# A change to a kernel

A Trainium2 kernel in raw Bass. Each change is traced through the code before it is run; then its result is given, and at the end why.

## The inputs

From the reference program:

~~~python
D_MODEL = 1024
BATCH = 1
SEQ = 512
DEPTH = 1
CHUNK = 64
SB_BLOCK = 128
SB_HEADS = 8
SB_HEAD_DIM = 64
SB_WIDTH = SB_HEADS * SB_HEAD_DIM
RET_HEADS = 8
RET_QK_DIM = 64
RET_V_DIM = 128
RET_QK_WIDTH = RET_HEADS * RET_QK_DIM
RET_V_WIDTH = RET_HEADS * RET_V_DIM
IN_COLS = 3 * SB_WIDTH + 2 * RET_QK_WIDTH + 2 * RET_V_WIDTH
N_BRANCHES = 2
ROPE_BASE = 10000.0
N_GROUPS = 4
EXPERTS_PER_GROUP = 4
N_EXPERTS = N_GROUPS * EXPERTS_PER_GROUP
TOP_K_IN_GROUP = 2
D_FF_EXPERT = 512
EPS = 1e-6
HEAD_DIM = 64
MIX_WIDTH = D_MODEL
N_HEADS_A = (MIX_WIDTH // 2) // HEAD_DIM
N_HEADS_B = (MIX_WIDTH // 2) // HEAD_DIM
D_NOPE = HEAD_DIM
D_ROPE = HEAD_DIM // 2
KV_RANK = 2 * HEAD_DIM
V_DIM = HEAD_DIM
IDX_HEADS = 8
IDX_DIM = HEAD_DIM
TOPK_MAX = 256
Q_BLOCK = 128
DILATED_PATTERNS = ((128, 1), (512, 4), (2048, 16))
CROSS_HEADS = 4
CROSS_HEAD_DIM = D_MODEL // CROSS_HEADS
MEM_TOKENS = 256
D_FF = 4 * D_MODEL
ROPE_THETA = 10000.0
NORM_EPS = 1e-6
_drawn_inputs = setup_inputs
def setup_inputs(seed=0):
    out = dict(first_inputs(seed))
    for name, value in second_inputs(seed + 1).items():
        if name != "x":
            out[name + "_2"] = value
    return out
def setup_inputs(seed=0):
    import zlib
    import numpy as np
    out = dict(_drawn_inputs(seed))
    spreads = {}
    factors = {'b_gate': 3.686,
     'ret_norm_g': 3.066,
     'b_group_router': 3.861,
     'b_expert_router': 4.508,
     'norm_mix_g_2': 3.004,
     'kv_norm_g_2': 8.0,
     'norm_cross_g_2': 8.0,
     'norm_mem_g_2': 8.0,
     'norm_mlp_g_2': 9.664,
     'norm_final_g_2': 7.425}
    for name, (base, spread) in spreads.items():
        noise = np.random.default_rng([zlib.crc32(name.encode()), seed]).standard_normal(out[name].shape)
        drawn = base * np.exp(spread * noise) if base else spread * noise
        out[name] = __import__('jax').numpy.asarray(drawn.astype(out[name].dtype))
    for name, factor in factors.items():
        out[name] = (out[name] * factor).astype(out[name].dtype)
    return out
~~~

## The kernel

This version passes the check below. Parts that the changes do not touch are left out, as marked.

~~~python
import numpy as np
import concourse.bass as bass
from concourse import mybir
F32 = mybir.dt.float32
FR = mybir.dt.float32r
I32 = mybir.dt.int32
U32 = mybir.dt.uint32
ACT = mybir.ActivationFunctionType
ALU = mybir.AluOpType
AX = mybir.AxisListType
P = 128
D = 1024
S = 512
KT = D // P
TB = S // P
HEADS = 8
HD = 64
RV = 128
NG, NE = 4, 16
NR = NG + NE
FF = 512
MEM = 256
CH_HEADS, CH_DIM = 4, 256
# ... lines 24 to 27 left out
BIG = 1e30
CHUNK_COLS = 2048
RING = 2
MOE_RING = 12
MOE_AHEAD = 6
MOE_HI = 4
PAIRS = NE // 2
SEG = {512: 0, 384: 512, 128: 896, 256: 1024}
SPAN = 1280
COLS = {}
# ... lines 38 to 51 left out
FIRST_CHUNK, FIRST_TILE = {}, {}
_c = _t = 0
for _name, _n in LAYERS:
    FIRST_CHUNK[_name], FIRST_TILE[_name] = _c, _t
# ... lines 56 to 59 left out
def build(nc, d):
    BASE = 16512
    def at(name, kb, shape, dt=F32):
        return nc.alloc_sbuf_tensor_at(name, shape, dt, offset=BASE + int(kb * 1024))
# ... lines 64 to 70 left out
    y_hi = at("y_hi", 80, [P, KT, S], FR)
    y_lo = at("y_lo", 96, [P, KT, S], FR)
# ... lines 73 to 77 left out
    before = at("before", 130, [P, P])
# ... lines 79 to 85 left out
    psum = nc.alloc_psum_tensor("psum", [P, 8, 512], F32)
    flat = psum[:, :, :].rearrange("p b n -> p (b n)")
# ... lines 88 to 90 left out
    tile_done = sem("tile_done")
    bank_free = sem("bank_free")
# ... lines 93 to 99 left out
    def split_hi(act, c, tiles_before, i=0, ti=0):
        if c >= N_CHUNKS:
            return
        if c >= RING:
            act.wait_ge(tile_done, tiles_before + ti)
        act.wait_ge(raw_landed[c % RING], 16 * (c // RING + 1) + 16 * i)
        act.activation(w_hi[c % RING][:, :], raw[c % RING][:, :], ACT.Copy).then_inc(hi_ready, 1)
# ... lines 107 to 123 left out
    def dense_sync(sp, name, after=None):
# ... lines 125 to 132 left out
    def dense_pool(pool, name, after=None, halves_first=False, splits=2):
# ... lines 134 to 144 left out
    def dense_act(act, name, evac=None, hooks=None, ahead=True, tile_hooks=None, splits=2):
        n, k = turns(name)
        c0, t0, per = FIRST_CHUNK[name], FIRST_TILE[name], per_chunk(name)
        if evac and t0:
            act.wait_ge(bank_free, t0 + 4)
        def body(i):
            for b in range(k):
                for m in range(per if evac else 0):
                    j = per * b + m
                    act.wait_ge(tile_done, t0 + 1 + j + k * per * i)
# ... lines 155 to 167 left out
    def dense_vector(dve, name, evac):
        n, k = turns(name)
        t0, per = FIRST_TILE[name], per_chunk(name)
        assert n == 1 or (k * per) % 4 == 0
        dve.wait_ge(bank_free, t0 + 4)
        def body(i):
            for j in range(k * per):
                evac(dve, i, j, (t0 + j) % 4)
        loop(dve, n, body)
    def three_pass(pe, out, lh, ll, rh, rl, first, last, **more):
        pe.matmul(out, lh, rh, start=first, stop=False, **more)
        pe.matmul(out, lh, rl, start=False, stop=False, **more)
        return pe.matmul(out, ll, rh, start=False, stop=last, **more)
    class Parts:
        def __init__(self, done, first=0):
            self.done, self.first = done, first
# ... lines 184 to 190 stand in the diff
            for b in range(k):
                slot = (c0 + b) % RING
                wh = w_hi[slot][:, :].rearrange("p (m k n) -> p m k n", k=kts, n=P)
# ... lines 194 to 213 stand in the diff
            for i in range(n):
                body(i)
        else:
            loop(pe, n, body)
    def dense_rows(pe, name, ah, al, hooks=None, norm=None):
        c0, t0 = FIRST_CHUNK[name], FIRST_TILE[name]
        for b in range(2):
            slot = (c0 + b) % RING
            wh, wl = (w[slot][:, :].rearrange("p (k n) -> p k n", n=S) for w in (w_hi, w_lo))
            pe.wait_ge(lo_ready, c0 + b + 1)
            for m in range(TB):
                bank = (t0 + m) % 4
                if b == 0:
                    pe.wait_ge(bank_free, t0 + m + 1)
                for k in range(4):
                    kt = 4 * b + k
                    if norm and m == 0:
                        norm.wait_split(pe, kt + 1)
                    mm = three_pass(pe, psum[:, bank, :], ah[:, kt, m * P:(m + 1) * P], al[:, kt, m * P:(m + 1) * P],
                                    wh[:, k, :], wl[:, k, :], kt == 0, kt == KT - 1)
                mm.then_inc(tile_done, 1)
# ... lines 235 to 240 left out
    class Norm:
        def __init__(self, tag, x, gain, temps_kb, n_tok=S, hi=None, lo=None, out=None, bank=0,
                     rstd_kb=None, y_kb=None, sums=True, deferred=False, more_sq=()):
# ... lines 244 to 262 left out
        def wait_split(self, eng, n=KT):
            eng.wait_ge(n_low, self.s + n)
# ... lines 265 to 290 left out
        def act_split(self, act):
            if self.hi is not None:
                for kt in range(KT):
                    act.wait_ge(n_scaled, KT * self.a + kt + 1)
                    act.activation(self.hi[:, kt, :], self.y[kt % 3][:, :], ACT.Copy).then_inc(n_high, 1)
# ... lines 296 to 301 left out
        def add_square(self, dve, kt):
# ... lines 303 to 308 left out
            dve.tensor_tensor(self.sum[:, :], a[:, :], b[:, :], ALU.add).then_inc(n_added, 1)
# ... lines 310 to 347 left out
    steps = {"dve": 0}
# ... lines 349 to 352 left out
    def add_residual(dve, name, norm=None, invert=True):
        t0 = FIRST_TILE[name]
# ... lines 355 to 368 left out
    def residual_act(act, name, norm, root=True, gained=None):
        c0, t0 = FIRST_CHUNK[name], FIRST_TILE[name]
# ... lines 371 to 400 left out
    fills = sem("fills")
# ... lines 402 to 426 left out
    def norm_qkv_vector(dve):
# ... lines 428 to 447 left out
        for kt in range(4):
            x_low(kt)
        first_low(1, hi_ready, lo_ready)
        for kt in range(4, KT):
            x_low(kt)
        for kt in range(1, 5):
            norm1.add_square(dve, kt)
        split_lo(dve, 1)
        for kt in range(5, KT):
# ... lines 457 to 472 left out
        for b in range(2):
            ins = dve.tensor_scalar(hide_r[:, b, :], neg_tri[:, :], BIG, None, ALU.mult)
# ... lines 475 to 490 left out
        for kt in range(4):
# ... lines 492 to 494 left out
        for kt in range(4, KT):
            x_high(kt)
        for kt in range(5):
            norm1.square(act, kt)
        split_hi(act, 1, 0)
        for kt in range(5, KT):
# ... lines 501 to 503 left out
        for kt in range(3):
            norm_high(kt)
        split_hi(act, 3, 4)
        for kt in range(3, KT):
# ... lines 508 to 516 left out
            def wait_split(self, pe, n):
                pe.wait_ge(u_low, n)
                if n == 1:
                    pe.wait_ge(first_low_done, 1)
                if n == 5:
                    pe.wait_ge(lo_ready, 1)
# ... lines 523 to 534 left out
    V_C, V_T = FIRST_CHUNK["ret_v"], FIRST_TILE["ret_v"]
# ... lines 536 to 552 left out
    def sticks_tensor(pe):
        def ret_v_tile(j):
            b, m = j // 4, j % 4
            wh = w_hi[(V_C + b) % RING][:, :].rearrange("p (m k n) -> p m k n", k=KT, n=P)
            wl = w_lo[(V_C + b) % RING][:, :].rearrange("p (m k n) -> p m k n", k=KT, n=P)
# ... lines 558 to 567 left out
        def scores(h):
# ... lines 569 to 587 left out
            pe.matmul(Z[h % 2][:, o:o + P], ident_r[:, :], hide_r[:, 0, :], start=False, stop=True,
                      skip_group_check=True).then_inc(z_done, 1)
# ... lines 590 to 603 left out
        def values(p):
            pe.wait_ge(w_done, 2 * p + 2)
            if p >= 1:
                pe.wait_ge(y_low, p)
            pe.wait_ge(bank_free, V_T + 4 + max(j + 1 for j in SECOND_V if j < UPTO_V[min(2 * p + 1, HEADS - 1)]))
            for j in range(TB):
                o, n = span(j)
                for h in (2 * p, 2 * p + 1):
                    r = HD * (h % 2)
                    mm = pe.matmul(psum[r:r + HD, 6, S - n:S], sb_v[:, j, h * HD:(h + 1) * HD], zw[h % 2][:, o:o + n],
                                   start=(j == 0), stop=(j == TB - 1), skip_group_check=True)
            mm.then_inc(y_done, 1)
# ... lines 616 to 807 left out
    DECAY_AT = (0, 1, 2, 3, 0, 1, 2, 0)
# ... lines 809 to 854 left out
        def values(h):
            if h >= 1:
                pe.wait_ge(rp_done, h + 1)
            if h >= 3:
                pe.wait_ge(rr_done, h - 2)
            for j in range(TB):
                o, n = span(j)
                if h == 0:
                    pe.wait_ge(*((first_block, BLOCKS_COUNTED + j + 1) if j < TB - 1 else (rp_done, 1)))
                mm = pe.matmul(psum[:, 5 + h % 3, S - n:S], ret_v[:, j, h * RV:(h + 1) * RV],
                               prod[h % 3][:, o:o + n], start=(j == 0), stop=(j == TB - 1), skip_group_check=True)
            mm.then_inc(rv_done, 1)
# ... lines 867 to 951 left out
        t0, c0 = FIRST_TILE["ret_g"], FIRST_CHUNK["ret_g"]
# ... lines 953 to 971 left out
        t0, c0 = FIRST_TILE["ret_out"], FIRST_CHUNK["ret_out"]
# ... lines 973 to 981 left out
        t0 = FIRST_TILE["ret_g"]
# ... lines 983 to 997 left out
        t0 = FIRST_TILE["ret_out"]
# ... lines 999 to 1034 left out
    def small(name, shape, dt=F32):
# ... lines 1036 to 1048 left out
    both = small("both", [P, TB, NE])
# ... lines 1050 to 1231 left out
    def route_vector(dve):
# ... lines 1233 to 1243 left out
        for q in range(TB):
            ins = dve.scalar_tensor_tensor(out=lg[:, q, :], in0=psum[:, 6, q * NR:(q + 1) * NR],
# ... lines 1246 to 1255 left out
        for q in range(TB):
            ins = dve.tensor_tensor(ml4[:, q], ml4[:, q], wide(gpen[:, q, :], [P, NG, 4], 2), ALU.add)
# ... lines 1258 to 1269 left out
        for k in range(2):
            ins = dve.tensor_tensor(pick[:, k], psum[:, 6, 0:TB * NE].rearrange("p (q e) -> p q e", e=NE),
                                    eoh[:, k], ALU.mult)
        link(dve, ins)
        for k in range(2):
            ins = dve.tensor_reduce(rank[:, k, :], pick[:, k], AX.X, ALU.add)
# ... lines 1276 to 1288 left out
        for v in range(TB):
            ins = dve.tensor_tensor(list_hot[:, :, v, :], tagged[:, :, :, :].rearrange("p k q e -> p (k q) e"),
# ... lines 1291 to 1453 left out
    def v_mem_tensor(pe, s):
        pe.wait_ge(moe_low, rounds_read[0] * (MOE_RING * PAIRS) + s + 1)
        wh, wl = (t[:, :].rearrange("p (m k n) -> p m k n", k=KT, n=P) for t in (ring_hi[s % MOE_HI], ring_lo[s]))
# ... lines 1457 to 1562 left out
    def combine_vector(dve):
        def add(n):
# ... lines 1565 to 1618 left out
    def combine_scalar(act):
        def gated(q):
            act.wait_ge(yrows_landed[q], 32)
            act.activation(ysum[:, q, :], yrow[0][q][:, :], ACT.Copy, scale=gates2[:, 0, q:q + 1]).then_inc(ys1, 1)
# ... lines 1623 to 1627 left out
        def high(q):
            act.wait_ge(y_scaled, q + 1)
            act.activation(x_hi[:, :, q * P:(q + 1) * P], hy[q % 2][:, :, :], ACT.Copy).then_inc(y_split, 1)
        def v_mem_out(j):
            s, m = j // 2, j % 2
            act.wait_ge(v_done, j + 1)
            act.activation(vc_out[m][:, 256 * s:256 * s + 256], psum[:, 7 * (j % 2), 0:256], ACT.Copy).then_inc(v_read, 1)
# ... lines 1635 to 1663 left out
        act.activation(r12[:, :], psum[:, 7, :], ACT.Copy).then_inc(r12_done, 1)
    def token_sums(pe, q):
        pe.wait_ge(esq_done, q + 1)
        for kt in range(KT):
# ... lines 1668 to 1688 left out
    q_a = at("q_sparse", 144, [P, HEADS, S])
    k_a = at("k_sparse", 160, [P, HEADS, S])
    k_r = at("k_rope", 176, [P, S])
    c_kv = at("c_kv", 90, [P, S])
    w_uv = at("w_uv", 94, [P, HEADS, HD])
    bias = at("kept_bias", 178, [P, SPAN])
    q_b = at("q_b", 183, [P, 4, S])
    k_b = at("k_b", 191, [P, 4, S])
# ... lines 1697 to 1701 left out
    w_uk = at("w_uk", 92, [P, HEADS, HD])
# ... lines 1703 to 1708 left out
    rot2 = Rotary("rot2", (96, 104), [("q_idx", 2, 8), ("q_rope", 1, 16), ("q_b", 2, 8), ("k_b", 2, 8)])
# ... lines 1710 to 1712 left out
    k_own, k_swapped = (at(f"keys_{n}", 191 + 2 * i, [P, S]) for i, n in enumerate(("own", "swapped")))
    KEY_SWAPS = [(0, 32, 32), (32, 0, 32), (HD, HD + 16, 16), (HD + 16, HD, 16)]
    SWAPPED, MOVED = 16 * len(KEY_SWAPS), 16 * len(KEY_SWAPS) + 32
    relu4 = [*relu, kv_rms, kv_rstd]
    kv_squared = sem("proj_kv_squared")
    proj_in, kv_steps, ql_done, \
        ql_read, li_done, li_relu, li_added, li_masked, x1_done, wi_read, wi_turned, wi_ready, k_rotated, k_moved = (
            sem("proj_" + n) for n in (
            "in", "kv_norm_steps", "q_lat", "q_lat_read", "index", "index_relu", "index_added", "index_masked", "residual",
# ... lines 1722 to 1729 stand in the diff
        sp.wait_ge(v_moved, 32)
        sp.dma_start(cos_k[:, :], d["cos_k"]).then_inc(proj_in, 16)
        sp.dma_start(sin_k[:, :], d["sin_k"]).then_inc(proj_in, 16)
        sp.dma_start(w_uk[:, :, :], d["w_uk"]).then_inc(proj_in, 16)
        sp.dma_start(w_uv[:, :, :], d["w_uv"]).then_inc(proj_in, 16)
        sp.dma_start(cos32[:, :], d["cos32"]).then_inc(narrow_in, 16)
        sp.dma_start(sin32[:, :], d["sin32"]).then_inc(narrow_in, 16)
        load_chunk(sp, KEYS_C + 2)
        sp.wait_ge(esq_done, TB)
        sp.wait_ge(xq_low, TB)
        o = SEG[P]
        sp.dma_start(bias[:, o:o + P], d["causal"][:, o:o + P]).then_inc(proj_in, 16)
# ... lines 1742 to 1749 left out
        for name in names:
# ... lines 1751 to 1753 left out
            else:
                if name == "q_b":
                    sp.wait_ge(ql_read, HEADS + 1)
                if name == "v_b":
                    sp.wait_ge(x1_done, KT)
                    sp.wait_ge(tables_done, 4)
                    sp.wait_ge(bank_free, FIRST_TILE["q_rope"] + 4)
                    sp.dma_start(dil_bias[:, :], d["dil_bias"]).then_inc(a_in, 16)
                    rot2.wait(sp, "q_b", 1)
                    rot2.wait(sp, "k_b", 1)
                    for r in (0, HD):
                        home, other = slice(r, r + HD), slice(HD - r, P - r)
                        sp.dma_start(k_other[other, :, :], k_b[home, :, 0:3 * P]).then_inc(a_in, 16)
# ... lines 1767 to 1769 left out
    def project_gpsimd(pool):
# ... lines 1771 to 1778 left out
        pool.tensor_tensor(k_both[0:KEY_ROWS, :], kc_t[0][0:KEY_ROWS, :], kc_t[1][0:KEY_ROWS, :], ALU.add).then_inc(k_rotated, 1)
        dense_pool(pool, "q_idx", after=lambda e, i, b: rot2.pool(e, "q_idx", b))
        pool.wait_ge(xq_low, TB)
        pool.wait_ge(lo_ready, FIRST_CHUNK["q_idx"] + 4)
        n = 2
        for t in (q_a, k_a):
            for rows, odd in ((slice(96, 128), 0), (slice(32, 64), 1)):
                heads = t[rows, :, :].rearrange("p (k c) n -> p k c n", c=2)[:, :, odd]
                pool.memset(heads, 0.0).then_inc(fills, 1)
                n += 1
                pool.wait_ge(fills, n)
# ... lines 1790 to 1793 left out
        for qt in range(1, TB):
            o = SEG[P * (qt + 1)] + P * qt
            pool.wait_ge(li_added, HEADS * qt)
            pool.affine_select(out=bias[:, o:o + P], in_=bias[:, o:o + P], compare_op=ALU.is_ge, fill=-BIG,
                               base=0, pattern=[[-1, P]], channel_multiplier=1).then_inc(li_masked, 1)
        split_lo(pool, FIRST_CHUNK["q_nope"] + 3)
        for name in ("q_rope", "q_b", "k_b"):
            dense_pool(pool, name, after=lambda e, i, b: rot2.pool(e, name, b), halves_first=True)
        dense_pool(pool, "v_b", splits=1)
    def project_scalar(act):
        act.wait_ge(tile_done, KEYS_T + 3)
        act.activation(k_own[0:KEY_ROWS, :], psum[0:KEY_ROWS, (KEYS_T + 1) % 4, :], ACT.Copy).then_inc(wi_read, 1)
        act.activation(wi[96:96 + HEADS, :], psum[96:96 + HEADS, (KEYS_T + 1) % 4, :], ACT.Copy,
                       scale=HEADS ** -0.5 * HD ** -0.5).then_inc(wi_read, 1)
        split_hi(act, KEYS_C + 2, KEYS_T + 3)
        act.wait_ge(bank_free, KEYS_T + 5)
        act.activation(kv_sq[:, :], c_kv[:, :], ACT.Square).then_inc(kv_squared, 1)
        dense_act(act, "q_idx")
        act.wait_ge(kv_steps, KV_SUMMED)
        act.activation(kv_rms[:, :], psum[:, 4, :], ACT.Sqrt, scale=1.0 / P, bias=col("eps")).then_inc(kv_steps, 1)
        act.wait_ge(wi_turned, 1)
        for q in range(TB):
            ins = act.activation(w_eff[:, q, :], psum[:, 5, q * HEADS:(q + 1) * HEADS], ACT.Copy,
# ... lines 1817 to 1822 stand in the diff
            if u >= 4:
# ... lines 1824 to 1833 stand in the diff
            for h in range(odd, HEADS, 2):
                ins = act.activation(k_a[r:r + 32, h, :], src[r:r + 32, :], ACT.Copy)
        ins.then_inc(ql_read, 1)
        for name in ("q_b", "k_b"):
            dense_act(act, name)
        dense_act(act, "v_b", lambda e, i, j, bank: j >= TB and e.activation(
            v_b[:, j - TB, :], psum[:, bank, :], ACT.Copy,
            scale=tok_r12[:, j - TB:j - TB + 1]).then_inc(bank_free, 2), splits=1,
            tile_hooks={5: lambda: act.preload_act_table_set("exp_and_others"), 6: lambda: weigh(act, 0, 0)})
    def project_vector(dve):
        dve.wait_ge(r12_done, 1)
        dve.wait_ge(bank_free, KEYS_T + 4)
        dve.wait_ge(tile_done, KEYS_T + 1)
        dve.tensor_tensor(c_kv[:, :], psum[:, KEYS_T % 4, :], r12[:, :], ALU.mult).then_inc(bank_free, 1)
        dve.wait_ge(proj_in, 80)
        for table in (cos_k, sin_k):
            ins = dve.tensor_tensor(table[:, :], table[:, :], r12[:, :], ALU.mult)
        link(dve, ins)
        dve.wait_ge(tile_done, KEYS_T + 3)
# ... lines 1853 to 1856 left out
        for kt in range(KT // 2):
# ... lines 1858 to 1861 left out
        for kt in range(KT // 2, KT):
# ... lines 1863 to 1870 left out
        for j in range(4):
            t = FIRST_TILE["q_nope"] + j
            dve.wait_ge(tile_done, t + 1)
            dve.tensor_tensor(q_a[0:HD, 2 * j, :], psum[0:HD, t % 4, :], r12[0:HD, :], ALU.mult)
            dve.tensor_tensor(q_a[HD:P, 2 * j + 1, :], psum[HD:P, t % 4, :], r12[HD:P, :], ALU.mult).then_inc(bank_free, 1)
        dve.wait_ge(wi_ready, 1)
        for u, (qt, h, o, n) in enumerate(INDEX):
# ... lines 1878 to 1881 left out
            else:
                dve.wait_ge(li_added, u)
                dve.scalar_tensor_tensor(out=bias[:, o:o + n], in0=relu4[u % 4][:, 0:n],
                                         scalar=w_eff[:, qt, h:h + 1], in1=bias[:, o:o + n],
                                         op0=ALU.mult, op1=ALU.add).then_inc(li_added, 1)
        def keep_eight(qt):
            o, n = SEG[P * (qt + 1)], P * (qt + 1)
            dve.wait_ge(li_masked, qt)
            link(dve, dve.max(top8[:, :], bias[:, o:o + n]))
            link(dve, dve.match_replace(bias[:, o:o + n], top8[:, :], bias[:, o:o + n], -3e38))
        rounds8 = [qt for qt in range(1, TB) for _ in range(TOPK // 8)]
        turns8 = [(12, lambda: rot2.vector(dve, "q_rope", 1, cos=cos32, sin=sin32)),
                  (22, lambda: rot2.vector(dve, "q_b", 1)), (29, lambda: rot2.vector(dve, "q_b", 1, 1)),
                  (35, lambda: rot2.vector(dve, "k_b", 1)), (40, lambda: rot2.vector(dve, "k_b", 1, 1))]
# ... lines 1896 to 1899 left out
            if done == 0:
                dve.wait_ge(tables_done, 4)
            done = upto
            turn()
        for qt in rounds8[done:]:
            keep_eight(qt)
        link(dve, dve.tensor_scalar(bias[:, 0:SEG[P]], bias[:, 0:SEG[P]], -2e38, -BIG, ALU.is_gt, ALU.mult))
        o = SEG[2 * P]
# ... lines 1908 to 1914 stand in the diff
            wh = w_hi[slot][:, :].rearrange("p (m k n) -> p m k n", k=KT, n=P)
            wl = w_lo[slot][:, :].rearrange("p (m k n) -> p m k n", k=KT, n=P)
            n = slice(2 * P * half, 2 * P * half + 2 * P)
            for kt in range(KT):
                mm = three_pass(pe, psum[:, (KEYS_T + m) % 4, n], wh[:, m, kt, :], wl[:, m, kt, :],
                                x_hi[:, kt, n], x_lo[:, kt, n], kt == 0 and half == 0, kt == KT - 1, skip_group_check=True)
            if half:
                mm.then_inc(tile_done, 1 + m)
# ... lines 1923 to 1937 left out
        dense_pe(pe, "q_idx", x_hi, x_lo)
# ... lines 1939 to 1944 left out
        dense_pe(pe, "q_nope", x_hi, x_lo)
# ... lines 1946 to 1948 left out
        pe.wait_ge(wi_ready, 1)
        pe.wait_ge(x1_done, KT)
        pe.wait_ge(kv_steps, KV_NORMED)
        pe.wait_ge(proj_in, 80)
        for u, (qt, h, o, n) in enumerate(INDEX):
            r = HD * (h % 2)
            if u >= 4:
                pe.wait_ge(li_relu, u - 3)
# ... lines 1957 to 1968 stand in the diff
    A_HEADS = 2 * HEADS
    score = [at(f"score{b}", 48 + 5 * b, [P, SPAN]) for b in range(3)]
    prob_t = [at(f"prob_t{b}", 63 + 5 * b, [P, SPAN]) for b in range(3)]
    snmax, ssum, sinv = ([at(f"{n}{b}", 78 + (3 * i + b) / 32 if b else 207.28125 + i / 32, [P, TB]) for b in range(3)]
                         for i, n in enumerate(("snmax", "ssum", "sinv")))
    v_a = at("v_a", 130.5, [P, TB, HEADS * HD])
    dil_bias = at("dil_bias", 139, [P, SPAN])
# ... lines 1976 to 1982 stand in the diff
        return score[h % 3] if h else first_score
# ... lines 1984 to 1990 stand in the diff
        pe.wait_ge(ql_read, HEADS + 1)
        pe.wait_ge(fills, 6)
        rot2.wait(pe, "q_rope", 0)
        for qt in reversed(range(TB)):
            n = P * (qt + 1)
            out = first_wide if qt == TB - 1 else first_rest[:, SEG[n] - S:SEG[n] - S + n]
            mm = pe.matmul(out, q_a[:, 0, qt * P:(qt + 1) * P], k_a[:, 0, 0:n], start=(qt != 0), stop=True,
                           skip_group_check=True)
            if qt in (TB - 1, 0):
                mm.then_inc(s_done, 1)
    def attend_tensor(pe):
        def scores(h):
            if h == HEADS:
                pe.wait_ge(a_in, 144 + 32)
            for qt in reversed(range(TB)):
                n = P * (qt + 1)
                q = slice(qt * P, (qt + 1) * P)
                if qt == TB - 1:
                    out = wide_z[h % 2]
# ... lines 2010 to 2018 stand in the diff
                elif qt == TB - 1:
                    lhs, rhs = q_b[r:r + HD, g, q], k_b[r:r + HD, g, 0:n]
                else:
                    r = HD - r
# ... lines 2023 to 2033 stand in the diff
        def transposes(h):
            for ready in (s_norm, s_norm_pool):
                pe.wait_ge(ready, COUNTED + h + 1)
            if h == 0:
                pe.wait_ge(va_read, COUNTED + TB)
            else:
                pe.wait_ge(t_read, COUNTED + 2 * h)
            for j in range(TB):
                o, n = span(j)
                for qt in range(j, TB):
                    src = SEG[P * (qt + 1)] + P * j
                    dst = o + P * (qt - j)
                    mm = pe.transpose(turned[:, dst:dst + P], score_of(h)[:, src:src + P], ident[:, :])
                if j in (0, TB - 1):
                    mm.then_inc(t_done, 1)
        def values(p):
            pe.wait_ge(t_read, COUNTED + 4 * p + 4)
            if p >= 1:
                pe.wait_ge(av_low, COUNTED + p)
            for j in range(TB):
                o, n = span(j)
                for h in (2 * p, 2 * p + 1):
                    r, v = HD * (h % 2), v_a if h < HEADS else v_b
# ... lines 2057 to 2065 stand in the diff
        scores(2)
        for k in range(A_HEADS - 2):
            transposes(k)
            if k >= 2 and k % 2 == 0:
                values(k // 2 - 1)
# ... lines 2071 to 2081 stand in the diff
            dve.tensor_tensor(y_lo[:, p, :], psum[:, 7, :], y_hi[:, p, :].bitcast(F32), ALU.subtract)\
               .then_inc(av_low, 1)
# ... lines 2084 to 2106 stand in the diff
            dve.reciprocal(sinv[b][:, :], ssum[b][:, :]).then_inc(s_inv, 1)
            dve.wait_ge(s_inv, COUNTED + h + 1)
            dve.tensor_scalar(score_of(h)[:, o:o + n], score_of(h)[:, o:o + n], sinv[b][:, 3:4], None, ALU.mult)\
# ... lines 2110 to 2131 stand in the diff
            ins.then_inc(s_exp, 1)
    def attend_scalar(act):
        def high(p):
            act.wait_ge(av_done, COUNTED + p + 1)
            act.activation(y_hi[:, p, :], psum[:, 7, :], ACT.Copy).then_inc(av_high, 1)
        def copy_t(h):
            if h >= 3:
                act.wait_ge(av_done, COUNTED + (h - 3) // 2 + 1)
            for part, (lo, hi) in enumerate(((0, S), (S, SPAN))):
                act.wait_ge(t_done, COUNTED + 2 * h + part + 1)
                act.activation(prob_t[h % 3][:, lo:hi], turned[:, lo:hi], ACT.Copy).then_inc(t_read, 1)
        def values_of_latents(q):
# ... lines 2144 to 2157 stand in the diff
                weigh(act, k + 2, 0)
            if k < A_HEADS:
                copy_t(k)
            if k + 2 < A_HEADS:
                weigh(act, k + 2, 1)
    def attend_gpsimd(pool):
        for h in range(A_HEADS):
            b = h % 3
            pool.wait_ge(s_inv, COUNTED + h + 1)
            for qt in (2, 1, 0):
                n, o = P * (qt + 1), SEG[P * (qt + 1)]
                ins = pool.tensor_scalar(score_of(h)[:, o:o + n], score_of(h)[:, o:o + n], sinv[b][:, qt:qt + 1], None, ALU.mult)
            ins.then_inc(s_norm_pool, 1)
        split_lo(pool, FIRST_CHUNK["out2"] + 1)
    norm_cross = Norm("norm_cross", res, "cross", 144, hi=x_hi, lo=x_lo, bank=4, deferred=True)
    norm_mlp = Norm("norm_mlp", res, "mlp", 160, hi=x_hi, lo=x_lo, bank=4, rstd_kb=200, deferred=True)
# ... lines 2174 to 2187 left out
    def cross_stage_sync(sp):
        for name in names7:
            dense_sync(sp, name)
            if name == "out2":
                sp.wait_ge(av_low, A_HEADS // 2)
# ... lines 2193 to 2197 left out
    def cross_stage_scalar(act):
        residual_act(act, "out2", norm_cross, root=False, gained=lambda t: norm_cross.high_gained(act, t))
        def exp(h):
            act.wait_ge(cs_max, COUNTED + h + 1)
            for q in range(TB):
                ins = act.activation(cs[h % 2][:, q, :], cross_z[h % 2][:, 256 * q:256 * (q + 1)], ACT.Exp, bias=cnm[h % 2][:, q:q + 1], scale=CH_DIM ** -0.5,
                                     accum_out=csm[h % 2][:, q:q + 1])
            ins.then_inc(cs_exp, 1)
        dense_act(act, "q_cross", hooks={0: lambda: norm_cross.act_root(act), 1: lambda: exp(0), 2: lambda: exp(1)})
        def copy_t(h):
            act.wait_ge(ct_done2, COUNTED + h + 1)
            if h >= 2:
                act.wait_ge(cv_done, COUNTED + 2 * (h - 1))
            for m in range(MEM // P):
                ins = act.activation(ct[h % 2][:, m, :], psum[:, turned_in(h, m), :], ACT.Copy)
            ins.then_inc(ct_read2, 1)
        def high(t):
            act.wait_ge(cv_done, COUNTED + t + 1)
            act.activation(y_hi[:, t, :], psum[:, 2 + t % 2, :], ACT.Copy).then_inc(cv_high, 1)
# ... lines 2217 to 2226 left out
    def cross_stage_vector(dve):
        def scaled(j):
            t = FIRST_TILE["q_cross"] + j
            dve.wait_ge(tile_done, t + 1)
# ... lines 2231 to 2234 left out
        def top(h):
            b = h % 2
            dve.wait_ge(cs_done, COUNTED + h + 1)
            link(dve, dve.tensor_reduce(cmx[b][:, :], cross_z[b].rearrange("p (q n) -> p q n", n=MEM), AX.X, ALU.max))
            dve.tensor_scalar(cnm[b][:, :], cmx[b][:, :], -CH_DIM ** -0.5, None, ALU.mult).then_inc(cs_max, 1)
        def normalise(h):
            b = h % 2
            dve.wait_ge(cs_exp, COUNTED + h + 1)
# ... lines 2243 to 2245 left out
        def low(t):
            dve.wait_ge(cv_high, COUNTED + t + 1)
# ... lines 2248 to 2269 left out
    def cross_stage_tensor(pe):
# ... lines 2271 to 2282 left out
        def transposes(h):
            pe.wait_ge(cs_norm, COUNTED + h + 1)
            if h == CH_HEADS - 1:
                pe.wait_ge(cs_exp, COUNTED + CH_HEADS - 1)
            elif h >= 1:
                pe.wait_ge(ct_read2, COUNTED + h)
            for m in range(MEM // P):
                if h == 0 and m == 1:
                    pe.wait_ge(bank_free, FIRST_TILE["o_cross"] + 4)
                for q in range(TB):
                    mm = pe.transpose(psum[:, turned_in(h, m), q * P:(q + 1) * P], cs[h % 2][:, q, m * P:(m + 1) * P], ident[:, :])
            mm.then_inc(ct_done2, 1)
        def values(h):
            pe.wait_ge(ct_read2, COUNTED + h + 1)
            for half in range(2):
                if h >= 1:
                    pe.wait_ge(cv_low, 2 * h - 1 + half)
                for m in range(MEM // P):
                    o = CH_DIM * h + P * half
                    mm = pe.matmul(psum[:, 2 + half, :], vc[:, m, o:o + P], ct[h % 2][:, m, :], start=(m == 0),
                                   stop=(m == 1))
                mm.then_inc(cv_done, 1)
# ... lines 2305 to 2399 left out
        for kt in range(KT):
# ... lines 2401 to 2403 left out
    def mlp_tensor(pe):
# ... lines 2405 to 2412 left out
        for q in range(TB):
            pe.matmul(psum[:, 4, q:q + 1], norm_end2.sum[:, q * P:(q + 1) * P], ones[:, 0:1], start=(q == 0), stop=False,
                      skip_group_check=True)
        pe.wait_ge(n_squared, KT * (norm_end2.u + 1))
        for q in range(TB):
            mm = pe.matmul(psum[:, 4, q:q + 1], norm_end2.sq[1][:, q * P:(q + 1) * P], ones[:, 0:1], start=False, stop=True,
                           skip_group_check=True)
# ... lines 2420 to 2491 left out
def _chunks(w, kts=KT):
    k, n = w.shape
    per = CHUNK_COLS // (kts * P)
# ... lines 2495 to 2505 left out
def _layout(v):
# ... lines 2507 to 2566 left out
    dil_bias = np.zeros((P, SPAN))
# ... lines 2568 to 2608 left out
~~~

## The check

Each version is built for the chip and then run in the instruction-level simulator with its race detector on. The run must end, and the outputs must be finite and agree with the reference within bounds. A version can fail by a data race, a semaphore race, a deadlock, NaN or inf, wrong values, a read of memory that it has not written, or a refusal by the build. The simulator fills memory that was never written with NaN and refuses most reads of bytes that still belong to an earlier tile.

## Change 1, to the kernel above

~~~diff
--- before.py
+++ after.py
@@ -184,7 +184,7 @@
         def wait_split(self, pe, n):
             pe.wait_ge(self.done, self.first + n)
     def dense_pe(pe, name, ah, al, n_tok=S, kts=KT, hooks=None,
-                 norm=None, tile_hooks=None, by_parts=False, step_hooks=None):
+                 norm=None, tile_hooks=None, by_parts=False, step_hooks=None, together=False):
         n, k = turns(name)
         c0, t0, per = FIRST_CHUNK[name], FIRST_TILE[name], per_chunk(name)
         def body(i):
@@ -194,20 +194,25 @@
                 wl = w_lo[slot][:, :].rearrange("p (m k n) -> p m k n", k=kts, n=P)
                 if not by_parts or b or i:
                     pe.wait_ge(lo_ready, c0 + b + 1 + k * i)
-                for m in range(per):
+                if together and b == 0 and i == 0:
+                    steps = [(m, kt) for kt in range(kts) for m in range(per)]
+                else:
+                    steps = [(m, kt) for m in range(per) for kt in range(kts)]
+                for m, kt in steps:
                     j = per * b + m
                     bank = (t0 + j) % 4
-                    pe.wait_ge(bank_free, t0 + j + 1 + k * per * i)
-                    for kt in range(kts):
-                        if step_hooks and k * per * i + j == 0 and kt in step_hooks:
-                            step_hooks[kt]()
-                        if norm and j == 0 and not (by_parts and i):
-                            norm.wait_split(pe, kt + 1)
-                        mm = three_pass(pe, psum[:, bank, 0:n_tok], wh[:, m, kt, :], wl[:, m, kt, :],
-                                        ah[:, kt, 0:n_tok], al[:, kt, 0:n_tok], kt == 0, kt == kts - 1)
-                    mm.then_inc(tile_done, 1)
-                    if tile_hooks and k * per * i + j in tile_hooks:
-                        tile_hooks[k * per * i + j]()
+                    if kt == 0:
+                        pe.wait_ge(bank_free, t0 + j + 1 + k * per * i)
+                    if step_hooks and k * per * i + j == 0 and kt in step_hooks:
+                        step_hooks[kt]()
+                    if norm and j == 0 and not (by_parts and i):
+                        norm.wait_split(pe, kt + 1)
+                    mm = three_pass(pe, psum[:, bank, 0:n_tok], wh[:, m, kt, :], wl[:, m, kt, :],
+                                    ah[:, kt, 0:n_tok], al[:, kt, 0:n_tok], kt == 0, kt == kts - 1)
+                    if kt == kts - 1:
+                        mm.then_inc(tile_done, 1)
+                        if tile_hooks and k * per * i + j in tile_hooks:
+                            tile_hooks[k * per * i + j]()
                 if hooks and k * i + b in hooks:
                     hooks[k * i + b]()
         if hooks or tile_hooks or step_hooks:
@@ -1722,8 +1727,9 @@
             "wi_read", "wi_turned", "wi_ready", "keys_rotated", "keys_moved"))
     INDEX = [(qt, h, SEG[P * (qt + 1)], P * (qt + 1)) for qt in range(1, TB) for h in range(HEADS)]
     names = ("q_idx", "q_nope", "q_rope", "q_b", "k_b", "v_b")
-    LATENT_AT = (4, 9, 14, 19)
-    LATENT_READ_AT = tuple(u + i for u in LATENT_AT for i in (2, 3))
+    LATENT_AT = (3, 8, 13, 18)
+    LATENT_READ_AT = (5, 7, 10, 12)
+    LATENT_BANK = (3, 0, 1, 2)
     KEYS_C, KEYS_T = FIRST_CHUNK["keys"], FIRST_TILE["keys"]
     def project_sync(sp):
         sp.wait_ge(yt_added, 2 * TB)
@@ -1817,6 +1823,10 @@
                                  scale=tok_r12[:, q:q + 1])
         ins.then_inc(wi_ready, 1)
         dense_act(act, "q_nope")
+        def latent_key(h):
+            r = HD * (h % 2)
+            act.wait_ge(ql_done, h // 2 + 1)
+            act.activation(k_a[r:r + HD, h, :], psum[r:r + HD, LATENT_BANK[h // 2], :], ACT.Copy).then_inc(ql_read, 1)
         for u in range(len(INDEX)):
             n = INDEX[u][3]
             act.wait_ge(li_done, u + 1)
@@ -1824,10 +1834,9 @@
                 act.wait_ge(li_added, u - 3)
             act.activation(relu4[u % 4][:, 0:n], psum[:, 4 + u % 4, 0:n], ACT.Relu).then_inc(li_relu, 1)
             if u in LATENT_READ_AT:
-                h = LATENT_READ_AT.index(u)
-                r = HD * (h % 2)
-                act.wait_ge(ql_done, h // 2 + 1)
-                act.activation(k_a[r:r + HD, h, :], psum[r:r + HD, h // 2, :], ACT.Copy).then_inc(ql_read, 1)
+                latent_key(LATENT_READ_AT.index(u))
+        for h in range(HEADS // 2, HEADS):
+            latent_key(h)
         dense_act(act, "q_rope")
         act.wait_ge(k_moved, MOVED)
         for src, r, odd in ((k_both, HD, 0), (k_r, 0, 1)):
@@ -1908,7 +1917,8 @@
         link(dve, dve.tensor_scalar(bias[:, o:o + 2 * P], bias[:, o:o + 2 * P], -2e38, -BIG, ALU.is_gt, ALU.mult))
     def project_tensor(pe):
         def latent_keys(p):
-            pe.matmul(psum[:, p, :], w_uk[:, 2 * p:2 * p + 2, :].rearrange("p h c -> p (h c)"), c_kv[:, :],
+            pe.wait_ge(bank_free, FIRST_TILE["q_rope"] + p + 1)
+            pe.matmul(psum[:, LATENT_BANK[p], :], w_uk[:, 2 * p:2 * p + 2, :].rearrange("p h c -> p (h c)"), c_kv[:, :],
                       start=True, stop=True).then_inc(ql_done, 1)
         def keys(m, half):
             slot = KEYS_C % RING
@@ -1957,12 +1967,11 @@
             mm = pe.matmul(psum[:, 4 + u % 4, 0:n], q_i[r:r + HD, h // 2, qt * P:(qt + 1) * P],
                            (k_i if r else k_both)[r:r + HD, 0:n], start=True, stop=True)
             mm.then_inc(li_done, 1)
-            if u == LATENT_AT[0]:
-                pe.wait_ge(bank_free, FIRST_TILE["q_rope"] + 4)
             if u in LATENT_AT:
                 latent_keys(LATENT_AT.index(u))
-        pe.wait_ge(ql_read, HEADS)
         for name in ("q_rope", "q_b", "k_b"):
+            if name != "k_b":
+                pe.wait_ge(ql_read, HEADS // 2 if name == "q_rope" else HEADS)
             dense_pe(pe, name, x_hi, x_lo)
         pe.wait_ge(li_relu, len(INDEX))
         dense_rows(pe, "v_b", x_hi, x_lo, hooks={0: lambda: first_scores(pe)})
@@ -1976,7 +1985,7 @@
     k_other = at("k_b_other", 104, [P, 4, 3 * P])
     q_other = [at(f"q_b_other{g}", kb, [P, 3 * P]) for g, kb in enumerate((88, 92, 110, 94))]
     wide_z = [psum[:, b, :] for b in range(2)]
-    rest_z = flat[:, 1024:1024 + SPAN - S]
+    rest_z = {2: flat[:, 1024:1024 + 3 * P], 1: flat[:, 1536:1536 + 2 * P], 0: flat[:, 1792:1792 + P]}
     turned = flat[:, 2048:2048 + SPAN]
     first_score = at("first_score", 80, [P, SPAN])
     def score_of(h):
@@ -1984,7 +1993,7 @@
     first_wide, first_rest = psum[:, 4, :], flat[:, 2560:2560 + SPAN - S]
     COUNTED = 8
     a_in = sem("att_in")
-    va_done, va_read, s_done, wide_read, rest_read, s_read, s_exp, s_inv, s_norm, s_norm_pool, t_done, t_read, \
+    va_done, va_read, s_done, wide_read, rest_read, s_mid, s_exp, s_inv, s_norm, s_norm_pool, t_done, t_read, \
         av_done, av_high, av_low = (
             z_done, z_abs, z_exp, z_ln, l_done, l_high, l_low, c_done, w_done, g_mul, g_hi, g_lo, m_add, m_hi, m_lo)
     def first_scores(pe):
@@ -2010,9 +2019,13 @@
                     if h >= 3:
                         pe.wait_ge(wide_read, COUNTED + h - 1)
                 else:
-                    out = rest_z[:, SEG[n] - S:SEG[n] - S + n]
-                    if h >= 2 and qt == TB - 2:
-                        pe.wait_ge(rest_read, COUNTED + h)
+                    out = rest_z[qt]
+                    if h >= 2 and qt:
+                        pe.wait_ge(rest_read, COUNTED + 3 * (h - 1) + (1 if qt == TB - 2 else 3))
+                if h == 1 and qt:
+                    pe.wait_ge(bank_free, FIRST_TILE["out2"] - 2 + 2 * (TB - 1 - qt))
+                if h == 2 and qt == TB - 1:
+                    pe.wait_ge(bank_free, FIRST_TILE["out2"] + 4)
                 r, g = HD * (h % 2), h % HEADS // 2
                 if h < HEADS:
                     lhs, rhs = q_a[:, h, q], k_a[:, h, 0:n]
@@ -2023,11 +2036,11 @@
                     lhs = q_other[g][r:r + HD, q]
                     rhs = k_other[r:r + HD, g, 0:n]
                 mm = pe.matmul(out, lhs, rhs, start=(qt != 0), stop=True, skip_group_check=True)
-                if qt in (TB - 1, 0):
-                    mm.then_inc(s_done, 1)
+                if qt != 1:
+                    mm.then_inc(s_mid if qt == TB - 2 else s_done, 1)
         def values_of_latents():
             pe.wait_ge(wide_read, COUNTED + 1)
-            pe.wait_ge(rest_read, COUNTED + 1)
+            pe.wait_ge(rest_read, COUNTED + 3)
             for q in range(TB):
                 pe.matmul(psum[:, 4 + q, :], c_kv[:, q * P:(q + 1) * P], w_uv[:, :, :].rearrange("p h v -> p (h v)"),
                           start=True, stop=True).then_inc(va_done, 1)
@@ -2057,9 +2070,6 @@
                     mm = pe.matmul(psum[r:r + HD, 7, S - n:S], v[:, j, (h % HEADS) * HD:(h % HEADS + 1) * HD],
                                    prob_t[h % 3][:, o:o + n], start=(j == 0), stop=(j == TB - 1), skip_group_check=True)
             mm.then_inc(av_done, 1)
-        pe.wait_ge(bank_free, FIRST_TILE["out2"] + 4)
-        pe.wait_ge(ql_read, HEADS + 1)
-        pe.wait_ge(fills, 6)
         rot2.wait(pe, "k_b", 1)
         scores(1)
         values_of_latents()
@@ -2071,11 +2081,12 @@
             if k + 3 < A_HEADS:
                 scores(k + 3)
         pe.wait_ge(wide_read, COUNTED + A_HEADS)
-        pe.wait_ge(rest_read, COUNTED + A_HEADS)
+        pe.wait_ge(rest_read, COUNTED + 3 * A_HEADS)
         last = A_HEADS // 2 - 1
-        dense_pe(pe, "out2", y_hi, y_lo, norm=Parts(av_low, COUNTED),
-                 step_hooks={4: lambda: [transposes(A_HEADS - 2), values(last - 1)],
-                             5: lambda: [transposes(A_HEADS - 1), values(last)]})
+        dense_pe(pe, "out2", y_hi, y_lo, norm=Parts(av_low, COUNTED), together=True,
+                 step_hooks={2: lambda: transposes(A_HEADS - 2),
+                             3: lambda: [values(last - 1), transposes(A_HEADS - 1)],
+                             4: lambda: values(last)})
     def attend_vector(dve):
         def low(p):
             dve.wait_ge(av_high, COUNTED + p + 1)
@@ -2084,23 +2095,28 @@
         def softmax(h, part):
             b = h % 3
             scale = (HD + 32) ** -0.5 if h < HEADS else HD ** -0.5
-            lo, blocks, z, read = ((0, (3,), wide_z[h % 2] if h else first_wide, wide_read),
-                                   (S, (2, 1, 0), rest_z if h else first_rest, rest_read))[part]
+            read = (wide_read, rest_read)[part]
             if h >= 3 and part == 0:
                 dve.wait_ge(t_done, COUNTED + 2 * (h - 2))
             if h == 0:
                 dve.wait_ge(proj_in, 80)
             if h == HEADS:
                 dve.wait_ge(a_in, 144 + 32)
-            dve.wait_ge(s_done, COUNTED + 2 * h + part + 1)
-            for qt in blocks:
+            for qt in ((3,), (2, 1, 0))[part]:
                 n = P * (qt + 1)
                 o = SEG[n]
-                ins = dve.tensor_tensor_reduce(
-                    out=score_of(h)[:, o:o + n], in0=z[:, o - lo:o - lo + n],
-                    in1=(bias if h < HEADS else dil_bias)[:, o:o + n], scale=-scale, scalar=3e38,
-                    op0=ALU.add, op1=ALU.min, accum_out=snmax[b][:, qt:qt + 1])
-            ins.then_inc(read, 1)
+                if h and qt == TB - 2:
+                    dve.wait_ge(s_mid, COUNTED + h)
+                else:
+                    dve.wait_ge(s_done, COUNTED + 2 * h + part + 1)
+                if h == 0:
+                    z = first_rest[:, o - S:o - S + n] if part else first_wide
+                else:
+                    z = rest_z[qt] if part else wide_z[h % 2]
+                dve.tensor_tensor_reduce(
+                    out=score_of(h)[:, o:o + n], in0=z, in1=(bias if h < HEADS else dil_bias)[:, o:o + n],
+                    scale=-scale, scalar=3e38, op0=ALU.add, op1=ALU.min,
+                    accum_out=snmax[b][:, qt:qt + 1]).then_inc(read, 1)
         def normalise(h):
             b, n, o = h % 3, S, SEG[S]
             dve.wait_ge(s_exp, COUNTED + h + 1)
@@ -2110,22 +2126,26 @@
                .then_inc(s_norm, 1)
         softmax(0, 0)
         softmax(0, 1)
+        softmax(1, 0)
         normalise(0)
-        softmax(1, 0)
         softmax(1, 1)
         for k in range(A_HEADS + 2):
             if k + 2 < A_HEADS:
                 softmax(k + 2, 0)
-                softmax(k + 2, 1)
             if k + 1 < A_HEADS:
                 normalise(k + 1)
+            if k + 2 < A_HEADS:
+                softmax(k + 2, 1)
             if k >= 3 and k % 2 == 1:
                 low((k - 3) // 2)
     def weigh(act, h, part):
         b = h % 3
-        act.wait_ge((wide_read, rest_read)[part], COUNTED + h + 1)
         for qt in ((3,), (2, 1, 0))[part]:
             n = P * (qt + 1)
+            if part:
+                act.wait_ge(rest_read, COUNTED + 3 * h + TB - 1 - qt)
+            else:
+                act.wait_ge(wide_read, COUNTED + h + 1)
             ins = act.activation(score_of(h)[:, SEG[n]:SEG[n] + n], score_of(h)[:, SEG[n]:SEG[n] + n], ACT.Exp,
                                  bias=snmax[b][:, qt:qt + 1], scale=-1.0, accum_out=ssum[b][:, qt:qt + 1])
         if part:
@@ -2144,14 +2164,17 @@
             act.wait_ge(va_done, COUNTED + q + 1)
             act.activation(v_a[:, q, :], psum[:, 4 + q, :], ACT.Copy).then_inc(va_read, 1)
         weigh(act, 0, 1)
-        for q in range(TB):
-            values_of_latents(q)
+        weigh(act, 1, 0)
+        values_of_latents(0)
+        values_of_latents(1)
+        weigh(act, 1, 1)
+        values_of_latents(2)
+        values_of_latents(3)
         for r in (0, HD):
             act.dma_start(q_other[3][HD - r:P - r, :], q_b[r:r + HD, 3, 0:3 * P]).then_inc(a_in, 16)
-        weigh(act, 1, 0)
-        weigh(act, 1, 1)
-        split_hi(act, FIRST_CHUNK["out2"] + 1, FIRST_TILE["out2"])
         for k in range(A_HEADS + 2):
+            if k == 4:
+                split_hi(act, FIRST_CHUNK["out2"] + 1, FIRST_TILE["out2"])
             if k >= 3 and k % 2 == 1:
                 high((k - 3) // 2)
             if k + 2 < A_HEADS:
~~~

### Trace

1. The hunks in order:
- `dense_pe`: `together` flattens (m, kt) and makes kt outer for the first chunk. It touches `bank_free`, `tile_done` and the hooks.
- Constants: `LATENT_AT`, `LATENT_READ_AT`, new `LATENT_BANK = (3, 0, 1, 2)`.
- `project_scalar`: `latent_key(h)`; heads 4 to 7 move behind the index loop (`ql_done`, `ql_read`, `k_a`).
- `project_tensor`: a `bank_free` wait per latent; `ql_read` waits of 4 before q_rope and 8 before q_b.
- `rest_z`: qt 2 in bank 2, qt 1 and qt 0 in bank 3. `s_read` becomes `s_mid` on `l_high`.
- `scores`: finer `rest_read` and `bank_free` waits, `s_mid`. Three waits leave `attend_tensor`.
- out2: `together`, hooks at kt 2, 3, 4.
- `softmax`/`weigh`: one `rest_read` count per block; DVE and ACT orders change; `split_hi` moves to k == 4.

2. `dense_pe` without `together`. The list is m outer, kt inner. `if kt == 0: wait bank_free` and `if kt == kts - 1: then_inc(tile_done, 1)` reproduce the old places. In a `loop` body `i` may be a register, but `together and ...` stops before `i == 0`. The local `steps` does not touch the outer dictionary. Closed.

3. Do the latent banks match their waits? Tile t waits `bank_free >= t + 1`, which says that tile t-4 is evacuated. `latent_keys(p)` waits `FIRST_TILE["q_rope"] + p + 1`, so its bank must be (T + p) % 4. Keys raise `tile_done` by 1 + 2 = 3, and q_idx and q_nope have four tiles each. The widths before keys look like multiples of four tiles, which gives T % 4 = 3 and banks 3, 0, 1, 2. `LAYERS` is left out, so this is a consistency and not a proof.

4. q_rope has 2 tiles (8 heads of 32 rows), banks 3 and 0. Those held latents 0 and 1, read by heads 0 to 3; `ql_read >= 4` covers them. q_b starts at bank 1 and waits for 8. k_b follows on the same queue. ACT reading banks 1 and 2 beside q_rope writes in 3 and 0 meets no shared bank.

5. Can the latents block? ACT reads head 0 at u=5, and the PE issued latent 0 at u=3; heads 2 and 3 are read at 10 and 12, after latent 1 at u=8. Heads 4 to 7 follow the loop and need latents issued at 13 and 18. The `bank_free` waits depend on q_nope evacuations, which DVE issues before `dve.wait_ge(wi_ready, 1)`. No cycle.

6. Waits removed from `attend_tensor`: `ql_read >= HEADS + 1` and `fills >= 6` are still in `first_scores`, earlier on the PE. The blanket `bank_free >= out2 + 4` needs replacements. With T(v_b) % 4 = 1, v_b's rows m = 0..3 use banks 1, 2, 3, 0. It counts 8 tiles, ACT adds 2 per row, and after row m the value is out2 - 2 + 2m. `scores(1)`: qt 3 waits out2 - 2 (bank 1, `wide_z[1]`), qt 2 waits out2 (bank 2), qt 1 waits out2 + 2 (bank 3). `scores(2)` qt 3 waits out2 + 4 for bank 0. Each number names the bank written.

7. Accumulation bits in bank 3: qt 1 has `start=True` over columns 0 to 255, then qt 0 has `start=False` at flat 1792, columns 256 to 383. The Trainium skill's PSUM page says that the first-matmul flag clears the whole bank's bits in the written quadrants and a later write without it overwrites where clear. So qt 0 overwrites. Head 0 keeps the old layout in `first_rest`.

8. Reuse of the rest banks: head h, qt 2 waits `8 + 3(h-1) + 1`, that is block qt 2 of h-1 read. For qt 1 the wait is `+3`, both bank 3 blocks read. At h=2 these are 12 and 14; at h=15, 51 and 53. The end waits 8 + 48 = 56 before out2 takes banks 1 and 2. `values_of_latents` waits 11, all of head 0. The wide banks still wait `COUNTED + h - 1`.

9. `s_done` rises at qt 3 and qt 0, two per head as before. `s_mid` rises once per head from h=1, and DVE waits `COUNTED + h`: 9 for h=1. This needs `l_high` to stand at 8 after the stick stage. Those lines are left out; the name stood unused in the same list as the other per-head counters. Later uses of `l_high` and `l_done` are also out of sight.

10. `weigh` part 1: qt 2, 1, 0 wait 8 + 3h + 1, 2, 3, matching DVE's increments in that order. Columns of `snmax`, `ssum` and the SEG ranges are disjoint. Is `ssum[b]` overwritten early? `weigh(k+2, 0)` follows `softmax(k+2, 0)`, which follows `normalise(k-1)` on DVE. `score[h % 3]` is guarded by `t_done >= 8 + 2(h-2)`.

11. Start order. ACT: `weigh(0,1)`, `weigh(1,0)`, latents 0 and 1, `weigh(1,1)`, latents 2 and 3. DVE: `softmax(1,0)`, `normalise(0)`, `softmax(1,1)`. `normalise(0)` needs `weigh(0,1)`, ahead of everything blocked. `va_done` needs only `scores(1)` and head 0's reads. `score[1]` may overlap operands of v_b, but `s_done` for head 1 comes after v_b on the PE, whose matmuls complete in order according to the skill's TensorE page. `q_other[3]` at 94 overlays `w_uv`; its DMA still follows all four `va_done` waits.

12. Middle trip, k=6: `softmax(8,0)` needs `scores(8)`, issued in PE trip 5, whose rest waits need `softmax(7,1)` of DVE trip 5. `normalise(7)` needs `weigh(7,1)` of ACT trip 5. PE `values(2)` needs `low(1)`, in DVE trip 5, after `high(1)` in ACT trip 5, after PE `values(1)` in trip 4. No cycle.

13. Tail. The PE loop ends with `transposes(13)` and `values(5)`. out2 kt 0 and 1 need `av_low` 9 and 10. The kt 2 hook, `transposes(14)`, needs `normalise(14)`, DVE trip 13. The kt 3 hook, `values(6)`, needs `copy_t(13)` and `low(5)`; then `transposes(15)` needs `copy_t(14)` and `normalise(15)`, DVE trip 14. `copy_t(15)` needs `av_done` 15, met by `values(6)`. The kt 4 hook, `values(7)`, needs `low(6)` and `copy_t(15)`; both follow `high(6)` in ACT trip 15. Then kt 7 waits 16, `low(7)` in DVE trip 17. No wait precedes its producer.

14. With kt outer, out2's first groups are open in banks 1 and 2, different banks; hooks write 4 to 6 and 7. The wait on part kt is taken at m=0, before m=1 reads the same `y_hi[:, kt]`. `tile_done` rises m=0 then m=1 at kt 7. `split_hi` at k == 4 waits on v_b's tiles, long done, and pool's `split_lo` comes after its head loop, so `lo_ready` still arrives for chunk 1.

15. No fault follows from the printed lines. The riskiest new access is `scores(1)` writing banks 1 to 3 beside v_b's evacuation; it closes with `pe.wait_ge(bank_free, FIRST_TILE["out2"] - 2 + 2 * (TB - 1 - qt))`. What remains open is the hidden tile numbering and the base of `l_high`. The forecast is a pass.

Verdict before the run: it passes the check (chance of passing: 85 in 100).

### Result

The version passed the check. It also gave the right result on a Trainium2 chip.

## Why change 1 passed

A near version failed with a data race:

~~~text
PsumBankConflict: PSUM bank conflict (core 0): DVE READ(psum) and the earlier PE WRITE(psum) both use PSUM bank 5, partitions 0-31, and nothing orders them: the earlier instruction is PE instruction #4759 and engine DVE is only synchronized with PE instructions through #4757.
Prior Instruction I-9313 :  PE Matmult out=[dt.float32@psum_set+2944:[[4096, 128], [1, 128]]] in=[dt.float32@k_sparse_279_set:[[4096, 128], [1, 128]], dt.float32@q_sparse_278_set:[[4096, 128], [1, 128]]] start_tensor_calc=False stop_tensor_calc=True tile_size=(128, 128) tile_position=(0, 0)  update:S[sb_exp]++1
[cut]
~~~

From that version to this one (the hunks that bear on the fault; 5 others are left out):

~~~diff
--- before.py
+++ after.py
@@ -2005,6 +2004,8 @@
             n = P * (qt + 1)
             out = first_wide if qt == TB - 1 else first_rest[:, SEG[n] - S:SEG[n] - S + n]
-            pe.matmul(out, q_a[:, 0, qt * P:(qt + 1) * P], k_a[:, 0, 0:n], start=(qt != 0), stop=True,
-                      skip_group_check=True).then_inc(s_done if qt in (TB - 1, 0) else s_mid, 1)
+            mm = pe.matmul(out, q_a[:, 0, qt * P:(qt + 1) * P], k_a[:, 0, 0:n], start=(qt != 0), stop=True,
+                           skip_group_check=True)
+            if qt in (TB - 1, 0):
+                mm.then_inc(s_done, 1)
     def attend_tensor(pe):
         def scores(h):
@@ -2106,8 +2106,8 @@
                 n = P * (qt + 1)
                 o = SEG[n]
-                if qt in (TB - 1, 0):
+                if h and qt == TB - 2:
+                    dve.wait_ge(s_mid, COUNTED + h)
+                else:
                     dve.wait_ge(s_done, COUNTED + 2 * h + part + 1)
-                else:
-                    dve.wait_ge(s_mid, COUNTED + 2 * h + TB - 1 - qt)
                 if h == 0:
                     z = first_rest[:, o - S:o - S + n] if part else first_wide
~~~

The easiest break is in head 0. `first_rest` starts at flat 2560, bank 5. Block qt 2 takes columns 2560 to 2943, qt 0 takes 2944 to 3071 (also bank 5), and qt 1 starts at 3072, bank 6. The PE issues them as 2, 1, 0, so DVE may read qt 2 only after qt 0 is written.

`if h and qt == TB - 2` keeps head 0 off `s_mid`. It falls to `s_done, COUNTED + 2 * h + part + 1`, 10, which the qt 0 matmul raises. Later heads may use `s_mid`: qt 2 is alone in bank 2, and qt 1 and qt 0 in bank 3 both wait for the second `s_done`.

The near version raised `s_mid` in `first_scores` after qt 2 and waited `COUNTED + 2 * h + TB - 1 - qt`, 9, for that block. The message fits: PE #4759 writes `psum_set+2944`, 128 columns, which is qt 0, while DVE is synchronized only through #4757, likely qt 2. The DVE instruction is not named; it is likely head 0's qt 2 read.

The rule is in the message and on the Trainium skill's PSUM page: two engines must be ordered by bank and quadrant, and disjoint columns do not help.

The trace in hindsight. Steps 6 to 8 carry most of the forecast: the out2 - 2, out2, out2 + 2 and out2 + 4 waits and the 12, 14, 51, 53 and 56 of `rest_read` all recount.

The place where the near version broke was passed over. Step 7 notes that head 0 keeps its layout, and step 9 gives only the 9 for h=1; neither sets head 0's qt 2 read against the later qt 0 write in bank 5. Step 15 names another access as riskiest.

Step 3 guessed the tile numbering, and step 9 rested on left-out lines for `l_high` at 8. The pass in the simulator and the right result on the chip suit both, without printing either value.

To carry over. When a wait on several PSUM blocks is split so that a reader starts after the first, work out each block's bank, for the special first head as well, and let the reader wait for the last write in its bank and quadrant.
